# A change to a kernel

A Trainium2 kernel in Tile. Each change is traced through the code before it is run; then its result is given, and at the end why.

## The inputs

From the reference program:

~~~python
D_MODEL = 2048
BATCH = 1
SEQ = 512
DEPTH = 1
CHUNK = 64
N_META = 16
FRONT_PAD = CHUNK - N_META
Q_BLOCK = 128
EPS = 1e-6
RET_WIDTH = D_MODEL // 2
RET_DV = 128
RET_HEADS = RET_WIDTH // RET_DV
RET_DK = 128
RET_QK = RET_HEADS * RET_DK
DIFF_WIDTH = D_MODEL // 2
DIFF_DH = 64
DIFF_DV = 2 * DIFF_DH
DIFF_HEADS = DIFF_WIDTH // DIFF_DV
DIFF_QK = DIFF_HEADS * 2 * DIFF_DH
MIX_WIDTH = RET_WIDTH + DIFF_WIDTH
IN_SIZES = [RET_QK, RET_QK, RET_WIDTH, RET_WIDTH, DIFF_QK, DIFF_QK, DIFF_WIDTH, DIFF_WIDTH]
IN_WIDTH = sum(IN_SIZES)
kernel_name = 'hymba_retention_diffattn_chunk_causal'
_drawn_inputs = setup_inputs
def setup_inputs(seed: int = 0) -> dict:
    key = jax.random.key(seed)
    ks = jax.random.split(key, 13)
    f32 = jnp.float32
    return {
        'x': jax.random.normal(ks[0], (BATCH, SEQ, D_MODEL), f32),
        'meta_tokens': jax.random.normal(ks[1], (N_META, D_MODEL), f32),
        'norm_g': 1.0 + 0.01 * jax.random.normal(ks[2], (DEPTH, D_MODEL), f32),
        'w_in': jax.random.normal(ks[3], (DEPTH, D_MODEL, IN_WIDTH), f32) * D_MODEL ** -0.5,
        'w_out': jax.random.normal(ks[4], (DEPTH, MIX_WIDTH, D_MODEL), f32) * MIX_WIDTH ** -0.5,
        'ret_norm_g': 1.0 + 0.01 * jax.random.normal(ks[5], (DEPTH, RET_WIDTH), f32),
        'diff_norm_g': 1.0 + 0.01 * jax.random.normal(ks[6], (DEPTH, DIFF_WIDTH), f32),
        'lambda_q1': 0.1 * jax.random.normal(ks[7], (DEPTH, DIFF_DH), f32),
        'lambda_k1': 0.1 * jax.random.normal(ks[8], (DEPTH, DIFF_DH), f32),
        'lambda_q2': 0.1 * jax.random.normal(ks[9], (DEPTH, DIFF_DH), f32),
        'lambda_k2': 0.1 * jax.random.normal(ks[10], (DEPTH, DIFF_DH), f32),
        'final_norm_g': 1.0 + 0.01 * jax.random.normal(ks[11], (D_MODEL,), f32),
    }
def setup_inputs(seed=0):
    import zlib
    import numpy as np
    out = dict(_drawn_inputs(seed))
    spreads = {}
    factors = {'norm_g': 5.747,
     'ret_norm_g': 55.812,
     'diff_norm_g': 64.0,
     'lambda_q1': 26.864,
     'lambda_k1': 41.952,
     'lambda_q2': 28.925,
     'lambda_k2': 43.862,
     'final_norm_g': 33.7}
    for name, (base, spread) in spreads.items():
        noise = np.random.default_rng([zlib.crc32(name.encode()), seed]).standard_normal(out[name].shape)
        drawn = base * np.exp(spread * noise) if base else spread * noise
        out[name] = __import__('jax').numpy.asarray(drawn.astype(out[name].dtype))
    for name, factor in factors.items():
        out[name] = (out[name] * factor).astype(out[name].dtype)
    return out
~~~

## The kernel

This version passes the check below. Parts that the changes do not touch are left out, as marked.

~~~python
from contextlib import ExitStack
import concourse.bass as bass
import concourse.tile as tile
from concourse import mybir
from concourse.masks import make_identity
from concourse._compat import with_exitstack
F32 = mybir.dt.float32
F32R = mybir.dt.float32r
BF16 = mybir.dt.bfloat16
AF = mybir.ActivationFunctionType
ALU = mybir.AluOpType
AX = mybir.AxisListType
P = 128
D = 2048
KT = D // P
SEQ = 512
# ... lines 17 to 22 stand in the diff
LAM_INIT = 0.2
OUT_GAIN = 0.8
K_SCALE = float(128.0 ** -0.5)
OMAX = float(2.0 ** 64 * (1.0 - 2.0 ** -23))
QMAX = float(2.0 ** 119 * (1.0 - 2.0 ** -20))
OFFSETS = {n: 1024 * i for i, n in enumerate(("rq", "rk", "rv", "rg", "dq", "dk", "dv", "dg"))}
@with_exitstack
def hymba_kernel(ctx: ExitStack, tc: tile.TileContext, x, meta, norm_g, w_in, w_out, g_ret, g_diff,
                 lam_vecs, final_g, dist_tab, decay_tab, out):
    nc = tc.nc
# ... lines 33 to 39 stand in the diff
    dr = ctx.enter_context(tc.tile_pool(name="dr", bufs=3, space=bass.MemoryType.DRAM))
    def f(t):
        return t.bitcast(F32)
    def pj(name):
        return ps.tile([P, 512], F32, tag="pj", bufs=3, name=name)
    def pm(name):
# ... lines 46 to 99 stand in the diff
        return parts
    def split_piece(i):
# ... lines 102 to 128 stand in the diff
    nc.sync.dma_start(out=gcol[:, HEADS:], in_=g_diff)
# ... lines 130 to 142 stand in the diff
    vec.tensor_copy(ones, ones32)
# ... lines 144 to 151 stand in the diff
    parts_x = [sm.tile([P, 3], F32, tag="pt4", name=f"parts_x{j}") for j in range(4)]
# ... lines 153 to 160 stand in the diff
            act.activation(jk, t, AF.Square, accum_out=to)
        else:
            vec.tensor_tensor_reduce(jk, t, t, op0=ALU.mult, op1=ALU.add, scale=1.0, scalar=0.0, accum_out=to)
    def row_rstd(j):
        ss = sm.tile([P, 1], F32, tag="ss", name=f"ss_x{j}")
        vec.reduce_sum(ss, parts_x[j][:, :used[j]], axis=AX.X)
# ... lines 167 to 173 stand in the diff
            vec.tensor_scalar(t, t, rstd_x[j][:, 0:1], None, op0=ALU.mult)
    first = pd("first")
    idle = pj("idle")
    def warm(n):
        for i in range(n):
            pe.transpose(idle[:, :P], ident, ident)
    def meta_rows():
        n = 4 * META
        jk = ap.tile([4 * META, 512], BF16, tag="p1_2", name="jk_m")
        part = sm.tile([P, 1], F32, tag="pt1", bufs=1, name="part_m")
        vec.tensor_tensor_reduce(jk, mt, mt, op0=ALU.mult, op1=ALU.add, scale=1.0, scalar=0.0,
                                 accum_out=part[:n])
# ... lines 186 to 191 left out
        yield
        vec.tensor_scalar(mt, mt, ss[:n, 0:1], None, op0=ALU.mult)
        pt = first[:, 0, :4 * n].rearrange("p (k n) -> p k n", n=n)
        for k in range(4):
            pe.transpose(pt[:, k, :], mt[:, k * P:(k + 1) * P], ident[:n, :n])
        yield
        um = ap.tile([P, 4, 4, META], F32, tag="p1_0", name="um")
# ... lines 199 to 208 stand in the diff
            bank = pd(f"ut_{i}_{s}")[:, 0, :] if (i, s) == (0, 3) else pm(f"ut_{i}_{s}")
# ... lines 210 to 252 stand in the diff
        m = meta_rows()
        warm(14)
        row_squares(0, 0, 8, act)
        next(m)
        next(m)
# ... lines 258 to 328 left out
        for s in range(9):
# ... lines 330 to 334 left out
            if s == 3:
                prefetch(6)
            if s > 0:
# ... lines 338 to 344 stand in the diff
    nc.sync.dma_start(out=dist, in_=dist_tab)
    neglam = cst.tile([P, 1], F32, name="neglam")
    def make_lambda():
        lp = sm.tile([P, 2, DH], F32, tag="lp", bufs=1, name="lp")
        lsum = sm.tile([P, 2], F32, tag="lsum", bufs=1, name="lsum")
        vec.tensor_tensor(out=lp, in0=lv[:, 0::2, :], in1=lv[:, 1::2, :], op=ALU.mult)
        vec.reduce_sum(lsum, lp, axis=AX.X)
        act.activation(lsum, lsum, AF.Exp)
        vec.tensor_tensor(out=neglam, in0=lsum[:, 0:1], in1=lsum[:, 1:2], op=ALU.subtract)
        vec.tensor_scalar(neglam, neglam, LAM_INIT, -1.0, op0=ALU.add, op1=ALU.mult)
        vec.tensor_scalar(gcol[:, HEADS:], gcol[:, HEADS:], OUT_GAIN, None, op0=ALU.mult)
    SK = 80
    zero = ap.tile([P, SEQ], F32, tag="p1_3", name="zero")
    vec.memset(zero, 0.0)
    v_st = {c: cst.tile([SK, P], F32R, name=f"v_st{c}") for c in "rd"}
    p_st = {"r": cst.tile([SK, 64], F32R, name="p_str"), "d": cst.tile([SK, SEQ], F32R, name="p_std")}
    for t in (*v_st.values(), *p_st.values()):
        vec.tensor_copy(t, zero[:SK, :t.shape[-1]])
    def stack_p(t, src):
# ... lines 364 to 370 stand in the diff
        sq = ap.tile([P, L], F32, tag="s2k", bufs=4, name=f"sq_{nm}")[:, :SEQ]
        sr = ap.tile([P, L], F32, tag="s2k", bufs=4, name=f"sr_{nm}")[:, :SEQ]
        act.activation(sq[:DH], oc[:DH], AF.Square, scale=0.5)
        act.activation(sr[:DH], oc[DH:], AF.Square, scale=0.5)
        vec.tensor_tensor(out=sq[:DH], in0=sq[:DH], in1=sr[:DH], op=ALU.add)
        sh = ap.tile([P, SEQ], F32R, tag="r2k", bufs=4, name=f"sh_{nm}")
        act.copy(out=sh[:DH], in_=sq[:DH])
        vec.tensor_tensor(out=sh[DH:], in0=sq[:DH], in1=f(sh[:DH]), op=ALU.subtract)
# ... lines 379 to 381 left out
        act.copy(out=sq[0:1, :], in_=ms[0:1, :])
# ... lines 383 to 389 left out
        pool.tensor_tensor(out=rc, in0=rc, in1=mc, op=ALU.mult)
        rd = dr.tile([P, 4], F32, tag="rd", name=f"rd_{nm}")
        nc.sync.dma_start(out=rd, in_=rc)
        bc = ap.tile([P, L], F32, tag="s2k", bufs=4, name=f"bc_{nm}")[:, :SEQ]
        nc.sync.dma_start(out=bc, in_=rd.rearrange("p j -> (p j)").rearrange("(o n) -> o n", o=1)
# ... lines 395 to 405 stand in the diff
            n = P if j < 4 else META
            pe.transpose(vp[:n, j, :], vT[:, starts[j]:starts[j] + n], ident)
        if centre:
            mu = sm.tile([P, 5], F32, tag="mu", name=f"mu_{nm}")
            vec.reduce_sum(mu[:, 0:4], vp[:, 0:4, :], axis=AX.X)
            vec.reduce_sum(mu[:META, 4:5], vp[:META, 4, :], axis=AX.X)
            vec.tensor_scalar(mu[:, 0:4], mu[:, 0:4], -1.0 / P, None, op0=ALU.mult)
# ... lines 413 to 417 left out
            src, m4 = vp[:META, 4, :], mu[:META, 4:5]
# ... lines 419 to 421 left out
        else:
            act.copy(out=vh, in_=vp[:, 0:4, :])
            vec.tensor_tensor(out=vl, in0=vp[:, 0:4, :], in1=f(vh), op=ALU.subtract)
            src = vp[:META, 4, :]
# ... lines 426 to 433 left out
    def ret_task(h, T):
        nm = f"r{h}"
        tab = ap.tile([P, 576], F32, tag="tab", name=f"tab{h}")
        nc.sync.dma_start(out=tab, in_=decay_tab[h])
        vh, vl = v_rows(T["rv"], nm, True)
        qh, ql = T["rq"]
        kh, kl = T["rk"]
        po = None
        t0s = [0, 64, 192, 320, 448]
        prev = None
        for i in range(6):
            if i < 5:
                n = P if i < 4 else META
                t0 = t0s[i]
                w = SEQ - t0
                off = 64 if i == 0 else 0
                s = pm(f"s_{nm}_{i}")
                kc = slice(i * P, i * P + n)
                acc3(s[:n, :w], kh[:, kc], kl[:, kc], qh[:, t0:], ql[:, t0:], True, True)
                pf = ap.tile([P, L], F32, tag="s2k", bufs=4, name=f"pf_{nm}_{i}")
                vec.tensor_tensor(out=pf[:n, :w], in0=s[:n, :w], in1=tab[:n, off:off + w], op=ALU.mult)
                if i < 4:
                    ph = ap.tile([P, SEQ], F32R, tag="r2k", bufs=4, name=f"ph_{nm}_{i}")
                    pl = ap.tile([P, SEQ], F32R, tag="r2k", bufs=4, name=f"pl_{nm}_{i}")
                    act.copy(out=ph[:, :w], in_=pf[:, :w])
                    vec.tensor_tensor(out=pl[:, :w], in0=pf[:, :w], in1=f(ph[:, :w]), op=ALU.subtract)
                else:
                    ph = pl = None
                    stack_p(p_st["r"], pf[:n, :w])
                cur = (t0, w, ph, pl)
            if prev is not None:
                if po is None:
                    po = pm(f"o_{nm}")
                t0, w, ph, pl = prev
                if i < 5:
                    acc3(po[:, t0:], vh[:, i - 1, :], vl[:, i - 1, :], ph[:, :w], pl[:, :w], i == 1, False)
                else:
                    pe.matmul(po[:, t0:], v_st["r"], p_st["r"], start=False, stop=True)
            prev = cur
            yield
        yield from finish(po, h, T, "rg", nm)
    def diff_task(h, T):
        nm = f"d{h}"
        vh, vl = v_rows(T["dv"], nm, False)
        slope = 2.0 ** -(h + 1)
        qs = T["dq"]
        ks = T["dk"]
        aa = []
        for b in range(4):
            w = 2 * 72 + P * b
            zz = sm.tile([P, 2], F32, tag="zz", name=f"zz_{nm}_{b}")
            pp = []
            for s in range(2):
                if b < 3:
                    sp = pm(f"s_{nm}_{b}_{s}")[:, :w]
# ... lines 489 to 491 left out
                else:
                    sp = pd(f"s_{nm}_{b}_{s}")[:, :, :HL]
                    for i in range(2):
                        for q in range(2):
                            pe.matmul(sp[:, q, :], qs[s][:, b * P:(b + 1) * P], ks[s][i][:, q * HL:(q + 1) * HL],
                                      start=i == 0, stop=i == 1)
                    shape = lambda t: t.rearrange("p (a b) -> p a b", b=HL)
# ... lines 499 to 505 stand in the diff
                vec.tensor_scalar(mx, mx, -slope, None, op0=ALU.mult)
                act.activation(p, p, AF.Exp, bias=mx, scale=slope, accum_out=zz[:, s:s + 1])
                pp.append(p)
                if b == 3 and s == 0:
                    yield
            rr = sm.tile([P, 2], F32, tag="rr", name=f"rr_{nm}_{b}")
            vec.reciprocal(rr, zz)
            vec.tensor_tensor(out=rr[:, 1:2], in0=rr[:, 1:2], in1=neglam, op=ALU.mult)
            vec.tensor_scalar(pp[1], pp[1], rr[:, 1:2], None, op0=ALU.mult)
            vec.scalar_tensor_tensor(pp[0], pp[0], rr[:, 0:1], pp[1], op0=ALU.mult, op1=ALU.add)
            aa.append(pp[0])
            yield
        tiles = [(META, 0, 0, 4), (P, 16, 0, 0), (P, 144, P, 1), (P, 272, 2 * P, 2), (P, 400, 3 * P, 3)]
        po = None
        prev = None
        for i in range(6):
# ... lines 522 to 528 left out
                    ah = ap.tile([P, SEQ], F32R, tag="r2k", bufs=4, name=f"ah_{nm}_{i}")
                    al = ap.tile([P, SEQ], F32R, tag="r2k", bufs=4, name=f"al_{nm}_{i}")
# ... lines 531 to 536 left out
            if prev is not None:
                if po is None:
                    po = pm(f"o_{nm}")
# ... lines 540 to 545 left out
            yield
        yield from finish(po, HEADS + h, T, "dg", nm)
    tasks = []
    def step():
        for t in list(tasks):
            try:
# ... lines 552 to 660 stand in the diff
    for ci, (n0, nw) in enumerate(chunks):
        last = ci == len(chunks) - 1
        np_ = nw * KT // 1024
        kpp = 1024 // nw
        if ci == 0:
            po = [pj("y0_0"), pj("y0_1"), pj("y0_2"), pm("y0_3")]
        elif ci == 1:
            d2 = pd("y1")
            po = [d2[:, 0, :], d2[:, 1, :], pm("y1_2"), pm("y1_3")]
        elif ci == 2:
            po = [pj("y2_0"), pj("y2_1"), pj("y2_2"), pm("y2_3")]
        elif ci == 3:
            d2 = pd("y3")
            po = [d2[:, 0, :], d2[:, 1, :], pm("y3_2"), pm("y3_3")]
        else:
            po = [pj("y4_0"), pj("y4_1"), pj("y4_2"), pm("y4_3")]
        def mms(k, wh, wl, toks, start, stop):
            for t in toks:
# ... lines 679 to 685 stand in the diff
            g0 = n0 % 512
            vec.tensor_tensor(out=dst, in0=dst, in1=fg[n0 // 512][:, g0:g0 + nw], op=ALU.mult)
            if ci == len(chunks) - 2:
                vec.reduce_sum(pre[:, t:t + 1], ssq[:, t, :ci + 1], axis=AX.X)
                vec.tensor_scalar(pre[:, t:t + 1], pre[:, t:t + 1], 1.0 / D, EPS, op0=ALU.mult, op1=ALU.add)
        if not last:
# ... lines 692 to 698 stand in the diff
                if ci == 0 and i == np_ - 1:
                    turns.reverse()
                for kk, k in turns:
                    last_k = k == (HEADS - 1 if ci == 0 else KT - 1)
# ... lines 703 to 717 stand in the diff
            prefetch(pi + np_)
            wt = [loaded.pop(pi + i) for i in range(np_)]
            for t in range(4):
                for k in range(KT):
                    mms(k, *wt[k // kpp](k % kpp), [t], k == 0, k == KT - 1)
                evac(t)
                rs = sm.tile([P, 1], F32, tag="ss", name=f"rs_{t}")
                pool.tensor_scalar(rs, ssq[:, t, ci:ci + 1], 1.0 / D, pre[:, t:t + 1], op0=ALU.mult, op1=ALU.add)
# ... lines 726 to 732 stand in the diff
                        act.activation(rows, rows, AF.Copy, scale=rs[:, 0:1])
                    (act if b == D else nc.sync).dma_start(out=out[t * P:(t + 1) * P, a:b], in_=rows)
        pi += np_
# ... lines 736 to 748 left out
def layout(inp):
# ... lines 750 to 754 left out
    arrays = [
# ... lines 756 to 763 left out
        ("final_g", a("final_norm_g").reshape(1, D)),
# ... lines 765 to 767 left out
    return [(n, np.ascontiguousarray(v)) for n, v in arrays]
def kernel(**inputs):
# ... lines 770 to 776 stand in the diff
        args.append(nc.dram_tensor(f"in_{n}_dram", v.shape, mybir.dt.from_np(v.dtype), kind="ExternalInput").ap())
    args.append(nc.dram_tensor("out_0_dram", (SEQ, D), mybir.dt.from_np(np.dtype("float32")),
# ... lines 779 to 783 left out
~~~

## The check

Each version is built for the chip and then run in the instruction-level simulator with its race detector on. The run must end, and the outputs must be finite and agree with the reference within bounds. A version can fail by a data race, a semaphore race, a deadlock, NaN or inf, wrong values, a read of memory that it has not written, or a refusal by the build. The simulator fills memory that was never written with NaN and refuses most reads of bytes that still belong to an earlier tile. Tile gives a tile its slot at its first write; tiles of one tag take their slots in the order in which the code first writes them, while other ready work may be reordered; a deadlock over slots is found when the kernel is built. The race detector takes semaphore waits and drains, with what follows from them, as order. Queue order serves between TensorE's matmuls and transposes, except in the row-tile case below; on another engine it does not order a compute instruction's write after an earlier compute instruction's read, whatever the distance. It also counts as data races, when nothing orders them, two engines on one PSUM bank and 32-partition quadrant, reads included; two matmuls from different row tiles of one tiling mode into one bank and quadrant; and two Pool instructions in which different Q7 cores both read or both write the same 16 partitions, the cores being counted from each operand's start partition. A wait on an engine's compute instruction covers its earlier compute instructions. Most reads of SBUF or PSUM bytes last written under another tensor's name are refused, padding included.

## Change 1, to the kernel above

~~~diff
--- before.py
+++ after.py
@@ -17,6 +17,8 @@
 META = 16
 L = META + SEQ
 HL = L // 2
+HM = META // 2
+HS = SEQ // 2
 HEADS = 8
 DH = 64
 EPS = 1e-6
@@ -33,7 +35,7 @@
     vec, act, pe, pool = nc.vector, nc.scalar, nc.tensor, nc.gpsimd
     cst = ctx.enter_context(tc.tile_pool(name="cst", bufs=1))
     big = ctx.enter_context(tc.tile_pool(name="big", bufs=1))
-    wp = ctx.enter_context(tc.tile_pool(name="wp", bufs=3))
+    wp = ctx.enter_context(tc.tile_pool(name="wp", bufs=2))
     ap = ctx.enter_context(tc.tile_pool(name="ap", bufs=1))
     sm = ctx.enter_context(tc.tile_pool(name="sm", bufs=4))
     ps = ctx.enter_context(tc.tile_pool(name="ps", bufs=1, space=bass.MemoryType.PSUM))
@@ -46,54 +48,46 @@
         return ps.tile([P, 512], F32, tag="m", bufs=3, name=name)
     def pd(name):
         return ps.tile([P, 2, 512], F32, tag="sd", bufs=1, name=name)
-    order = [("rv", "rq", "rk", "rg", "dv", "dq", "dk", "dg")] * (HEADS - 1)
-    order.append(("dv", "dq", "dk", "dg", "rv", "rq", "rk", "rg"))
     pieces = []
     w_in_t, w_out_t = (w.rearrange("(k p) n -> p k n", p=P) for w in (w_in, w_out))
-    for h in range(HEADS):
-        for name in order[h]:
-            c0 = OFFSETS[name] + h * P
-            for half in range(2):
-                pieces.append((w_in_t[:, half * 8:half * 8 + 8, c0:c0 + P], P))
+    def w_piece(name, h, half):
+        c0 = OFFSETS[name] + h * P
+        return w_in_t[:, half * 8:half * 8 + 8, c0:c0 + P]
+    for name in ("rv", "rq", "rk", "rg"):
+        for half in range(2):
+            pieces.append((w_piece(name, 0, half), P))
     OUT0 = len(pieces)
-    pairs = [slice(k, k + 2) for k in (0, 2, 4, 8, 10, 12)] + [slice(6, 15, 8), slice(7, 16, 8)]
+    kpairs = [slice(k, k + 2) for k in (0, 2, 4, 8, 10, 12)] + [slice(6, 15, 8), slice(7, 16, 8)]
     chunks = [(0, 512), (512, 512), (1024, 512), (1536, 256), (1792, 256)]
     for n0, nw in chunks:
         n = 1024 // nw
-        for ks in pairs if n0 == 0 else [slice(k, k + n) for k in range(0, KT, n)]:
+        for ks in kpairs if n0 == 0 else [slice(k, k + n) for k in range(0, KT, n)]:
             pieces.append((w_out_t[:, ks, n0:n0 + nw], nw))
     loaded = {}
     state = {"n": 0}
     raws = {}
+    def raw_tile(src, nw, nm):
+        r = wp.tile([P, 1024], F32, tag="wr", bufs=5, name=nm)
+        nc.sync.dma_start(out=r.rearrange("p (k n) -> p k n", n=nw), in_=src)
+        return r
     def load_raw(upto):
         for i in range(len(raws), min(upto, len(pieces))):
             src, nw = pieces[i]
-            if i == 3:
-                raws[i] = [ap.tile([P, SEQ], F32, tag=t, name=f"wr{i}_{t}") for t in ("sgr", "sgd")]
-                for j, r in enumerate(raws[i]):
-                    nc.sync.dma_start(out=r.rearrange("p (k n) -> p k n", n=nw),
-                                      in_=src[:, j * 4:j * 4 + 4, :])
-                continue
-            r = wp.tile([P, 1024], F32, tag="wr", name=f"wr{i}")
-            nc.sync.dma_start(out=r.rearrange("p (k n) -> p k n", n=nw), in_=src)
-            raws[i] = [r[:, :512], r[:, 512:]]
-            if i >= 4:
-                raws[i] = [r]
+            raws[i] = raw_tile(src, nw, f"wr{i}")
     def split(raw, hi, lo, eng=vec):
         act.copy(out=hi, in_=raw)
         eng.tensor_tensor(out=lo, in0=raw, in1=f(hi), op=ALU.subtract)
     def place(i):
         nw = pieces[i][1]
-        if i < 2 or i == len(pieces) - 4:
-            parts = [(ap.tile([P, 512], F32R, tag="r2k", bufs=4, name=f"wh{i}_{j}"),
-                      ap.tile([P, 512], F32R, tag=("vh", "vl")[i % 2], bufs=2, name=f"wl{i}_{j}")) for j in range(2)]
-        elif i == 2:
-            parts = [[ap.tile([P, L], F32R, tag=f"{t}{j}", name=f"w{i}_{t}{j}")[:, :512] for t in ("dkh", "dkl")]
-                     for j in range(2)]
+        if i < 4:
+            c = big.tile([P, 2, 1024], F32R, tag=("s3h", "s3l", "s4h", "s4l")[i], name=f"wc{i}")
+            parts = [(c[:, 0, j:j + 512], c[:, 1, j:j + 512]) for j in (0, 512)]
+        elif i == len(pieces) - 4:
+            parts = [[ap.tile([P, 512], F32R, tag="r2k", bufs=4, name=f"w{t}{i}_{j}") for t in "hl"] for j in range(2)]
+        elif i == len(pieces) - 3:
+            parts = [(vbuf[j][0], vbuf[j][1]) for j in range(2)]
         else:
-            hi, lo = (wp.tile([P, 1024], F32R, tag=t, name=f"{t}{i}") for t in ("wh", "wl"))
-            n = 1024 // len(raws[i])
-            parts = [(hi[:, j:j + n], lo[:, j:j + n]) for j in range(0, 1024, n)]
+            parts = [[wp.tile([P, 1024], F32R, tag=t, name=f"{t}{i}") for t in ("wh", "wl")]]
         kp = 1024 // nw // len(parts)
         views = [[t.rearrange("p (k n) -> p k n", n=nw) for t in p] for p in parts]
         loaded[i] = lambda k: [t[:, k % kp, :] for t in views[k // kp]]
@@ -102,27 +96,29 @@
         parts = place(i)
         n = 1024 // len(parts)
         for j, (hi, lo) in enumerate(parts):
-            split(raws[i][j] if len(raws[i]) == len(parts) else raws[i][0][:, j * n:(j + 1) * n], hi, lo)
+            split(raws[i][:, j * n:(j + 1) * n], hi, lo)
     def prefetch(upto):
-        load_raw(upto)
+        load_raw(upto + 1)
         while state["n"] < min(upto, len(pieces)):
             split_piece(state["n"])
             state["n"] += 1
     def piece(i):
-        prefetch(i + 3)
+        prefetch(i + 2)
         return loaded.pop(i)
-    xt = big.tile([P, 4, D], F32, tag="mix", name="xt")
+    xt = [big.tile([P, D], F32, tag=t, name=f"xt_{t}") for t in ("s1h", "s1l", "s2h", "s2l")]
     mt = ap.tile([4 * META, 512], F32, tag="s2k", bufs=4, name="mt")
     def load_x(j, q):
         sl = slice(q * 1024, (q + 1) * 1024)
-        nc.sync.dma_start(out=xt[:, j, sl], in_=x[j * P:(j + 1) * P, sl])
+        nc.sync.dma_start(out=xt[j][:, sl], in_=x[j * P:(j + 1) * P, sl])
     load_x(0, 0)
     nc.sync.dma_start(out=mt, in_=meta)
     load_x(0, 1)
     load_x(1, 0)
     load_x(1, 1)
+    gn = cst.tile([P, KT], F32, name="gn")
+    nc.sync.dma_start(out=gn, in_=norm_g)
     load_raw(4)
-    lv = cst.tile([P, 4, DH], F32, name="lv")
+    lv = ap.tile([P, 4, DH], F32, tag="tab", name="lv")
     nc.sync.dma_start(out=lv.rearrange("p a d -> p (a d)"), in_=lam_vecs.broadcast_to([P, 4 * DH]))
     gcol = cst.tile([P, 2 * HEADS], F32, name="gcol")
     nc.sync.dma_start(out=gcol[:, :HEADS], in_=g_ret)
@@ -130,13 +126,11 @@
     for j in (2, 3):
         load_x(j, 0)
         load_x(j, 1)
-    load_raw(6)
+    load_raw(5)
     ident = cst.tile([P, P], F32, name="ident")
     make_identity(nc, ident)
     mhalf = cst.tile([P, 4], F32, name="mhalf")
     pool.memset(mhalf, -0.5)
-    gn = cst.tile([P, KT], F32, name="gn")
-    pool.dma_start(out=gn, in_=norm_g)
     ones32 = ap.tile([P, P], F32, tag="p1_1", name="ones32")
     vec.memset(ones32, 1.0 / P)
     ones = cst.tile([P, P], F32R, name="ones")
@@ -144,8 +138,13 @@
     sel = cst.tile([4 * META, 4, META], F32, name="sel")
     for q in range(4):
         vec.reduce_sum(sel[:, q, :], ident[:4 * META, :4 * META].rearrange("p (q t) -> p t q", t=META), axis=AX.X)
-    uh = big.tile([P, KT, L], F32R, tag="uh", name="uh")
-    ul = big.tile([P, KT, L], F32R, tag="ul", name="ul")
+    ua = [big.tile([P, KT, HL], F32R, tag=f"a{t}", name=f"ua{t}") for t in "hl"]
+    uc = [big.tile([P, 8, HL], F32R, tag=f"c{t}", name=f"uc{t}") for t in "hl"]
+    ud = [big.tile([P, 8, HL], F32R, tag=f"d{t}", name=f"ud{t}") for t in "hl"]
+    def u_at(lo, kt, half):
+        if half == 0:
+            return ua[lo][:, kt, :]
+        return (uc, ud)[kt // 8][lo][:, kt % 8, :]
     def rsqrt_rows(r, n, nm):
         pool.tensor_scalar(r[:n], r[:n], 1.0 / D, EPS, op0=ALU.mult, op1=ALU.add)
         pool.tensor_tensor(out=r[:n], in0=r[:n], in1=mhalf[:n, 0:1], op=ALU.pow)
@@ -153,8 +152,8 @@
     used = [0] * 4
     rstd_x = {}
     def row_squares(j, c0, c1, eng):
-        t = xt[:, j, c0 * P:c1 * P]
-        jk = ap.tile([P, 1024], BF16, tag=("p2", "p2", "dq0", "dq1")[j], bufs=2 if j < 2 else 1, name=f"jk_x{j}_{c0}")[:, :(c1 - c0) * P]
+        t = xt[j][:, c0 * P:c1 * P]
+        jk = ap.tile([P, 1024], BF16, tag=("p2", "p1_3", "rqh", "rql")[j], name=f"jk_x{j}_{c0}")[:, :(c1 - c0) * P]
         to = parts_x[j][:, used[j]:used[j] + 1]
         used[j] += 1
         if eng is act:
@@ -167,7 +166,7 @@
         rsqrt_rows(ss, P, f"x{j}")
         rstd_x[j] = ss
     def scale_rows(j, c0, c1, eng):
-        t = xt[:, j, c0 * P:c1 * P]
+        t = xt[j][:, c0 * P:c1 * P]
         if eng is act:
             act.activation(t, t, AF.Copy, scale=rstd_x[j][:, 0:1])
         else:
@@ -199,10 +198,15 @@
         g = gn.rearrange("p (q k o) -> p k q o", k=4, o=1).broadcast_to([P, 4, 4, META])
         vec.tensor_tensor(out=um, in0=pt.rearrange("p k (q t) -> p k q t", t=META), in1=g, op=ALU.mult)
         src = um.rearrange("p k q t -> p q k t")
-        hi, lo = (u[:, :, :META].rearrange("p (q k) t -> p q k t", k=4) for u in (uh, ul))
-        act.copy(out=hi, in_=src)
+        ends = []
+        for u, qs, m0 in ((ua, slice(0, 4), 0), (uc, slice(0, 2), HM), (ud, slice(2, 4), HM)):
+            hi, lo = (t[:, :, :HM].rearrange("p (q k) t -> p q k t", k=4) for t in u)
+            ends.append((src[:, qs, :, m0:m0 + HM], hi, lo))
+        for s_, hi, lo in ends:
+            act.copy(out=hi, in_=s_)
         yield
-        vec.tensor_tensor(out=lo, in0=src, in1=f(hi), op=ALU.subtract)
+        for s_, hi, lo in ends:
+            vec.tensor_tensor(out=lo, in0=s_, in1=f(hi), op=ALU.subtract)
     groups = {}
     def turn(i, s, j):
         if j == 0:
@@ -210,43 +214,39 @@
             groups[i, s] = bank.rearrange("p (k n) -> p k n", k=2)
         for k in range(2):
             c = 2 * s + k
-            pe.transpose(groups[i, s][:, k, j * P:(j + 1) * P], xt[:, 2 * i + j, c * P:(c + 1) * P], ident)
+            pe.transpose(groups[i, s][:, k, j * P:(j + 1) * P], xt[2 * i + j][:, c * P:(c + 1) * P], ident)
     def u_hi(i, s):
         for k in range(2):
             kt = 2 * s + k
-            act.activation(uh[:, kt, span_u(i)], groups[i, s][:, k, :], AF.Copy, scale=gn[:, kt:kt + 1])
+            act.activation(u_at(0, kt, i)[:, HM:], groups[i, s][:, k, :], AF.Copy, scale=gn[:, kt:kt + 1])
     def u_lo(i, s):
         for k in range(2):
             kt = 2 * s + k
-            vec.scalar_tensor_tensor(ul[:, kt, span_u(i)], groups[i, s][:, k, :], gn[:, kt:kt + 1],
-                                     f(uh[:, kt, span_u(i)]), op0=ALU.mult, op1=ALU.subtract)
-    def span_u(i):
-        return slice(META + 2 * P * i, META + 2 * P * (i + 1))
-    def products(o, kt, get, which, span, first, last):
-        a, b = span
+            vec.scalar_tensor_tensor(u_at(1, kt, i)[:, HM:], groups[i, s][:, k, :], gn[:, kt:kt + 1],
+                                     f(u_at(0, kt, i)[:, HM:]), op0=ALU.mult, op1=ALU.subtract)
+    def products(o, kt, get, which, half, keys, first, last):
         w_ = get(kt % 8)[which == 2]
-        u_ = (uh, ul, uh)[which]
-        pe.matmul(o, w_, u_[:, kt, a:b], start=first, stop=last)
+        u_ = u_at(which == 1, kt, half)
+        pe.matmul(o, w_, u_ if keys else u_[:, HM:], start=first, stop=last)
     def first_two():
         pv = [pj("pj_rv0_0")[:, :HL], pj("pj_rv0_1")[:, :HL]]
         pq = pj("pj_rq0_0")
-        outs = [pv, [pq[:, :HL - META], pq[:, HL - META:]]]
-        spans = [[(0, HL), (HL, L)], [(META, HL), (HL, L)]]
+        outs = [pv, [pq[:, :HS], pq[:, HS:]]]
         parts = {}
         gets = {}
         done = {}
         def run(i, half, s, which):
             for kt in (2 * s, 2 * s + 1):
                 n = done[i, half] = done.get((i, half), 0) + 1
-                products(outs[i][half], kt, gets[2 * i + kt // 8], which, spans[i][half], n == 1, n == 3 * KT)
+                products(outs[i][half], kt, gets[2 * i + kt // 8], which, half, i == 0, n == 1, n == 3 * KT)
         def w_hi(i, j):
             if j == 0:
                 parts[i] = place(i)
                 gets[i] = loaded.pop(i)
-            act.copy(out=parts[i][j][0], in_=raws[i][j])
+            act.copy(out=parts[i][j][0], in_=raws[i][:, j * 512:j * 512 + 512])
         def w_lo(i, j, eng):
             hi, lo = parts[i][j]
-            eng.tensor_tensor(out=lo, in0=raws[i][j], in1=f(hi), op=ALU.subtract)
+            eng.tensor_tensor(out=lo, in0=raws[i][:, j * 512:j * 512 + 512], in1=f(hi), op=ALU.subtract)
         def w_split(i, j, eng):
             w_hi(i, j)
             w_lo(i, j, eng)
@@ -338,7 +338,7 @@
                 for i in range(2):
                     for which in (0, 2, 1):
                         run(i, 1, s - 1, which)
-        return [(pv[0], 0, HL), (pv[1], HL, L)], [(pq, META, L)]
+        return pv, [pq[:, :HS], pq[:, HS:]]
     with tc.manual_schedule():
         outs_rv, outs_rq = first_two()
     dist = cst.tile([P, L], F32, name="dist")
@@ -364,7 +364,9 @@
         act.copy(out=t[0:META], in_=src)
         act.copy(out=t[64:64 + META], in_=src)
         vec.tensor_tensor(out=t[32:32 + META], in0=src, in1=f(t[0:META]), op=ALU.subtract)
-    mix = {"f": big.tile([P, 2 * HEADS, SEQ], F32, tag="mix", name="mixf")}
+    spilled = {}
+    heads_mix = {}
+    vbuf = []
     def finish(po, col, T, gate, nm):
         oc = ap.tile([P, L], F32, tag="s2k", bufs=4, name=f"oc_{nm}")[:, :SEQ]
         vec.tensor_scalar(oc, po, OMAX, -OMAX, op0=ALU.min, op1=ALU.max)
@@ -395,11 +397,20 @@
                           .broadcast_to([P, SEQ]))
         yield
         vec.tensor_tensor(out=oc, in0=oc, in1=bc, op=ALU.mult)
-        vec.scalar_tensor_tensor(mix["f"][:, col, :], oc, gcol[:, col:col + 1], T[gate], op0=ALU.mult, op1=ALU.mult)
+        vec.scalar_tensor_tensor(oc, oc, gcol[:, col:col + 1], T[gate], op0=ALU.mult, op1=ALU.mult)
+        if col in heads_mix:
+            hi, lo = heads_mix[col]
+        else:
+            hi, lo = (ap.tile([P, SEQ], F32R, tag="r2k", bufs=4, name=f"mx{t}_{nm}") for t in "hl")
+        act.copy(out=hi, in_=oc)
+        vec.tensor_tensor(out=lo, in0=oc, in1=f(hi), op=ALU.subtract)
+        if col not in heads_mix:
+            spilled[col] = dr.tile([P, 2, SEQ], F32, tag=f"mx{col}", bufs=1, name=f"mx{col}")
+            for j, t in enumerate((hi, lo)):
+                nc.sync.dma_start(out=spilled[col][:, j, :], in_=f(t))
     def v_rows(vT, nm, centre):
         vp = pd(f"vp_{nm}").rearrange("p a b -> p (a b)")[:, :640].rearrange("p (j e) -> p j e", e=P)
-        vh = ap.tile([P, 4, P], F32R, tag="vh", bufs=2, name=f"vh_{nm}")
-        vl = ap.tile([P, 4, P], F32R, tag="vl", bufs=2, name=f"vl_{nm}")
+        vh, vl = (t.rearrange("p (j e) -> p j e", e=P) for t in vbuf[nm[0] == "d"])
         vs = v_st[nm[0]]
         starts = [0, 128, 256, 384, 512] if centre else [16, 144, 272, 400, 0]
         for j in range(5):
@@ -499,7 +510,7 @@
                 if s == 0:
                     p = ap.tile([P, w], F32, tag=f"p1_{b}", name=f"p_{nm}_{b}_{s}")
                 else:
-                    p = ap.tile([P, L], F32, tag="p2", bufs=2, name=f"p_{nm}_{b}_{s}")[:, :w]
+                    p = ap.tile([P, L], F32, tag="p2", name=f"p_{nm}_{b}_{s}")[:, :w]
                 mx = sm.tile([P, 1], F32, tag="mx", name=f"mx_{nm}_{b}_{s}")
                 vec.tensor_tensor_reduce(shape(p), shape(dist[:, 384 - P * b:]), sp, op0=ALU.add, op1=ALU.max,
                                          scale=1.0, scalar=-3e38, accum_out=mx)
@@ -552,109 +563,231 @@
                 next(t)
             except StopIteration:
                 tasks.remove(t)
-    def project(pi, keys, nm):
-        outs = [pj(f"pj_{nm}_0")] + ([pj(f"pj_{nm}_1")] if keys else [])
-        spans = [(0, HL), (HL, L)] if keys else [(META, L)]
-        outs = [o[:, :b - a] for o, (a, b) in zip(outs, spans)]
+    def key_parts(t, half):
+        return ((t[:, half * HM:half * HM + HM], slice(0, HM)),
+                (t[:, META + half * HS:META + half * HS + HS], slice(HM, HL)))
+    def both_parts(t):
+        return ((t[:, :META].rearrange("p (a b) -> p a b", b=HM), slice(0, HM)),
+                (t[:, META:].rearrange("p (a b) -> p a b", b=HS), slice(HM, HL)))
+    def new_key(name, nm):
+        return [ap.tile([P, L], F32R, tag=name + t, name=f"{nm}{t}") for t in "hl"]
+    def put_key(hl, parts, src):
+        for dst, cols in parts:
+            d, sv = dst(hl[0]), src(cols)
+            act.activation(d, sv, AF.Copy, scale=K_SCALE)
+            vec.scalar_tensor_tensor(dst(hl[1]), sv, K_SCALE, f(d), op0=ALU.mult, op1=ALU.subtract)
+    def new_query(name, nm):
+        return [ap.tile([P, SEQ], F32R, tag="rq" + t, name=f"{nm}_{t}") for t in "hl"]
+    def put_rq(hl, half, src):
+        hi, lo = (t[:, half * HS:half * HS + HS] for t in hl)
+        act.copy(out=hi, in_=src)
+        vec.tensor_tensor(out=lo, in0=src, in1=f(hi), op=ALU.subtract)
+    def put_dq(ts, half, src, h):
+        c = DH ** -0.5 * 2.0 ** (h + 1)
+        for s, t in enumerate(ts):
+            sv = src[s * DH:(s + 1) * DH]
+            hi, lo = (t[a:a + DH, half * HS:half * HS + HS] for a in (0, DH))
+            act.activation(hi, sv, AF.Copy, scale=c)
+            vec.scalar_tensor_tensor(lo, sv, c, f(hi), op0=ALU.mult, op1=ALU.subtract)
+    def put_dk(src):
+        for s in range(2):
+            t1, t2 = kbuf[:, 2 * s, :], kbuf[:, 2 * s + 1, :]
+            for (d1, cols), (d2, _) in zip(both_parts(t1[:DH]), both_parts(t2[:DH])):
+                sv = src[s * DH:(s + 1) * DH, :, cols]
+                act.copy(out=d1, in_=sv)
+                vec.tensor_tensor(out=d2, in0=sv, in1=f(d1), op=ALU.subtract)
+            for t in (t1, t2):
+                nc.sync.dma_start(out=f(t[DH:]), in_=f(t[:DH]))
+        return [(kbuf[:, 2 * s, :], kbuf[:, 2 * s + 1, :]) for s in range(2)]
+    def project(pi, keys, nm, between):
+        outs = [pj(f"pj_{nm}_{i}")[:, :HL if keys else HS] for i in range(2)]
         for half in range(2):
             get = piece(pi + half)
             for kt in range(half * 8, half * 8 + 8):
                 for which in range(3):
-                    for o, sp in zip(outs, spans):
-                        products(o, kt, get, which, sp, kt == 0 and which == 0, kt == KT - 1 and which == 2)
-            if half == 0:
-                step()
-        return [(o, a, b) for o, (a, b) in zip(outs, spans)]
-    def to_vT(outs, nm):
-        vT = ap.tile([P, L], F32, tag="vT", name=f"vT_{nm}")
-        for o, a, b in outs:
-            act.copy(out=vT[:, a:b], in_=o)
-        return vT
-    def to_gate(outs, tag, nm):
-        (o, a, b), = outs
-        sg = ap.tile([P, SEQ], F32, tag=tag, name=f"sg_{nm}")
-        act.activation(sg, o, AF.Silu)
-        return sg
-    heads_mix = []
-    def split_mix(k):
-        hi, lo = heads_mix[k]
-        act.copy(out=hi, in_=mix["f"][:, k, :])
-        vec.tensor_tensor(out=lo, in0=mix["f"][:, k, :], in1=f(hi), op=ALU.subtract)
-    def early_mix():
-        for k, tags in enumerate((("dkh0", "dkl0"), ("dkh1", "dkl1"), ("dq0", "dq1"))):
-            w = SEQ if tags[0] == "dq0" else L
-            heads_mix.append([ap.tile([P, w], F32R, tag=t, name=f"mix_{t}")[:, :SEQ] for t in tags])
-            split_mix(k)
-    pi = 0
+                    for i, o in enumerate(outs):
+                        products(o, kt, get, which, i, keys, kt == 0 and which == 0, kt == KT - 1 and which == 2)
+            between()
+        return outs
+    sums = {}
+    def sums_of_u():
+        for i in range(1, 5):
+            sums[i] = [big.tile([P, 8, HL], F32R, tag=f"s{i}{t}", name=f"s{i}{t}") for t in "hl"]
+        for k in range(0, 8, 2):
+            sl = slice(k, k + 2)
+            def whole(name, u, ks, tag, bufs=1):
+                t = ap.tile([P, 2, HL], F32, tag=tag, bufs=bufs, name=f"{name}_{k}")
+                pool.tensor_tensor(out=t, in0=f(u[0][:, ks, :]), in1=f(u[1][:, ks, :]), op=ALU.add)
+                return t
+            def out(i, t):
+                act.copy(out=sums[i][0][:, sl, :], in_=t)
+                vec.tensor_tensor(out=sums[i][1][:, sl, :], in0=t, in1=f(sums[i][0][:, sl, :]), op=ALU.subtract)
+            c = whole("fc", uc, sl, "s2k", 4)
+            d = whole("fd", ud, sl, "s2k", 4)
+            vec.tensor_tensor(out=d, in0=c, in1=d, op=ALU.add)
+            out(1, d)
+            a1 = whole("fa", ua, sl, "p1_3")
+            vec.tensor_tensor(out=d, in0=d, in1=a1, op=ALU.subtract)
+            out(2, d)
+            a2 = whole("fb", ua, slice(8 + k, 10 + k), "p2")
+            vec.tensor_tensor(out=c, in0=a1, in1=c, op=ALU.subtract)
+            out(3, c)
+            vec.tensor_tensor(out=a2, in0=a2, in1=d, op=ALU.subtract)
+            out(4, a2)
+            yield
+    pair_list = []
     for h in range(HEADS):
-        T = {}
-        for name in order[h]:
-            nm = f"{name}{h}"
-            keys = name[1] in "vk"
-            if h == HEADS - 1 and name == "rg":
-                early_mix()
-            if pi == 0:
-                outs = outs_rv
-            elif pi == 2:
-                outs = outs_rq
+        ps_ = [("rv", "rk"), ("rq", "rg"), ("dv", "dk"), ("dq", "dg")]
+        ps_ = ps_[2:] if h == 0 else ps_[2:] + ps_[:2] if h == HEADS - 1 else ps_
+        pair_list += [(h, *p_) for p_ in ps_]
+    ORDER = ("P3", "P7", "P1", "P6", "P2", "P5", "P4")
+    raw_w = {}
+    split_w = {}
+    def load_pair(n):
+        if n < len(pair_list) and n not in raw_w:
+            h, ka, kb = pair_list[n]
+            raw_w[n] = {b: raw_tile(w_piece(k, h, half), P, f"{b}_{n}")
+                        for b, k, half in (("b22", kb, 1), ("b12", kb, 0), ("b11", ka, 0), ("b21", ka, 1))}
+    def prepare(i):
+        n, j = divmod(i, 7)
+        if n >= len(pair_list):
+            return
+        load_pair(n)
+        w, pn = raw_w[n], ORDER[j]
+        key = {"P3": "b22", "P7": "b22", "P1": "b11", "P6": "b22", "P2": "b21", "P5": "b12", "P4": "b21"}[pn]
+        hl = [wp.tile([P, 1024], F32R, tag=t, name=f"{t}_{n}_{pn}") for t in ("wh", "wl")]
+        split(w[key], *hl)
+        split_w[i] = [t.rearrange("p (k n) -> p k n", n=P) for t in hl]
+        if pn == "P3":
+            vec.tensor_tensor(out=w["b22"], in0=w["b22"], in1=w["b12"], op=ALU.subtract)
+        elif pn == "P1":
+            vec.tensor_tensor(out=w["b22"], in0=w["b22"], in1=w["b11"], op=ALU.add)
+            pool.tensor_tensor(out=w["b12"], in0=w["b12"], in1=w["b11"], op=ALU.subtract)
+        elif pn == "P2":
+            pool.tensor_tensor(out=w["b21"], in0=w["b21"], in1=w["b22"], op=ALU.subtract)
+    def product(i, o, keys, add=False):
+        pn = ORDER[i % 7]
+        wh, wl = split_w.pop(i)
+        u = {"P1": [t[:, :8] for t in ua], "P2": [t[:, 8:] for t in ua], "P4": ud,
+             "P3": sums[4], "P5": sums[1], "P6": sums[2], "P7": sums[3]}[pn]
+        c0 = 0 if keys else HM
+        for w_, lo, kt in [(wh, lo, kt) for kt in range(8) for lo in range(2)] + [(wl, 0, kt) for kt in range(8)]:
+            pe.matmul(o, w_[:, kt, :], u[lo][:, kt, c0:], start=not add and w_ is wh and kt == 0 and lo == 0,
+                      stop=w_ is wl and kt == 7, skip_group_check=add)
+    def run_pair(n, T):
+        h, ka, kb = pair_list[n]
+        keys = ka[1] == "v"
+        w = HL if keys else HS
+        nm = f"{ka}{kb}{h}"
+        i0 = 7 * n
+        def snap(o, tag, dst=None):
+            t = dst if dst is not None else ap.tile([P, HL], F32, tag=tag, name=f"{tag}_{nm}")[:, :w]
+            act.copy(out=t, in_=o)
+            return t
+        def add(dst, x, y, eng=vec):
+            eng.tensor_tensor(out=dst, in0=x, in1=y, op=ALU.add)
+        def run(j, o, more=False):
+            prepare(i0 + j + 1)
+            product(i0 + j, o, keys, more)
+        s37 = ap.tile([P, 2, HL], F32, tag="s37", name=f"s37_{nm}")[:, :, :w]
+        p3 = pj(f"p3_{nm}")[:, :w]
+        run(0, p3)
+        snap(p3, None, s37[:, 0, :])
+        step()
+        v = pj(f"v_{nm}")[:, :w]
+        run(1, v)
+        snap(v, None, s37[:, 1, :])
+        x = pj(f"x_{nm}")[:, :w]
+        run(2, x)
+        s1 = snap(x, "s1")
+        load_pair(n + 1)
+        step()
+        y = pj(f"y_{nm}")[:, :w]
+        run(3, y)
+        su2, su25 = (ap.tile([P, HL], F32, tag=t, name=f"{t}_{nm}")[:, :w] for t in ("su2", "su25"))
+        add(su2, s1, y)
+        run(4, x, True)
+        if keys:
+            vT = ap.tile([P, L], F32, tag="vT", name=f"vT_{nm}")
+            T[ka] = vT
+            for d, cols in key_parts(vT, 0):
+                act.copy(out=d, in_=x[:, cols])
+        else:
+            T[ka] = new_query(ka, f"{ka}{h}")
+            (put_rq(T[ka], 0, x) if ka == "rq" else put_dq(T[ka], 0, x, h))
+        step()
+        run(5, y, True)
+        add(su25, s1, y)
+        if ka in ("rq", "dq"):
+            T[kb] = ap.tile([P, SEQ], F32, tag="sg" + kb[0], name=f"sg_{kb}{h}")
+            for half in range(2):
+                add(T[kb][:, half * HS:half * HS + HS], su25, s37[:, half, :], pool)
+            act.activation(T[kb], T[kb], AF.Silu)
+        else:
+            for half in range(2):
+                add(s37[:, half, :], su25, s37[:, half, :], pool)
+            if kb == "rk":
+                T[kb] = new_key(kb, f"{kb}{h}")
+                for (d1, cols), (d2, _) in zip(*(both_parts(t) for t in T[kb])):
+                    act.activation(d1, s37[:, :, cols], AF.Copy, scale=K_SCALE)
+                    vec.scalar_tensor_tensor(d2, s37[:, :, cols], K_SCALE, f(d1), op0=ALU.mult, op1=ALU.subtract)
             else:
-                outs = project(pi, keys, nm)
-            pi += 2
-            if name in ("rv", "dv"):
-                T[name] = to_vT(outs, nm)
-            elif name in ("rg", "dg"):
-                T[name] = to_gate(outs, "sg" + name[0], nm)
-            elif name in ("rq", "rk"):
-                w = L if keys else SEQ
-                hi = ap.tile([P, w], F32R, tag=name + "h", name=f"{nm}h")
-                lo = ap.tile([P, w], F32R, tag=name + "l", name=f"{nm}l")
-                for o, a, b in outs:
-                    sl = slice(a, b) if keys else slice(0, SEQ)
-                    if keys:
-                        act.activation(hi[:, sl], o, AF.Copy, scale=K_SCALE)
-                        vec.scalar_tensor_tensor(lo[:, sl], o, K_SCALE, f(hi[:, sl]), op0=ALU.mult, op1=ALU.subtract)
-                    else:
-                        act.copy(out=hi[:, sl], in_=o)
-                        vec.tensor_tensor(out=lo[:, sl], in0=o, in1=f(hi[:, sl]), op=ALU.subtract)
-                T[name] = (hi, lo)
-            elif name == "dq":
-                (o, a, b), = outs
-                c = DH ** -0.5 * 2.0 ** (h + 1)
-                T[name] = []
-                for s in range(2):
-                    t = ap.tile([P, SEQ], F32R, tag=f"dq{s}", name=f"{nm}_{s}")
-                    src = o[s * DH:(s + 1) * DH]
-                    act.activation(t[:DH], src, AF.Copy, scale=c)
-                    vec.scalar_tensor_tensor(t[DH:], src, c, f(t[:DH]), op0=ALU.mult, op1=ALU.subtract)
-                    T[name].append(t)
-            else:
-                T[name] = []
-                for s in range(2):
-                    t1 = ap.tile([P, L], F32R, tag=f"dkh{s}", name=f"{nm}h_{s}")
-                    t2 = ap.tile([P, L], F32R, tag=f"dkl{s}", name=f"{nm}l_{s}")
-                    for o, a, b in outs:
-                        src = o[s * DH:(s + 1) * DH]
-                        act.copy(out=t1[:DH, a:b], in_=src)
-                        act.copy(out=t1[DH:, a:b], in_=src)
-                        vec.tensor_tensor(out=t2[:DH, a:b], in0=src, in1=f(t1[:DH, a:b]), op=ALU.subtract)
-                        vec.tensor_tensor(out=t2[DH:, a:b], in0=src, in1=f(t1[DH:, a:b]), op=ALU.subtract)
-                    T[name].append((t1, t2))
-            if pi == 8:
-                make_lambda()
-            if name == "rk":
-                tasks.append(ret_task(h, T))
-            if name == "dk":
-                tasks.append(diff_task(h, T))
-            step()
-    mh = big.tile([P, KT, SEQ], F32R, tag="uh", name="mh")
-    ml = big.tile([P, KT, SEQ], F32R, tag="ul", name="ml")
-    early = len(heads_mix)
-    for k in range(early, KT):
-        heads_mix.append((mh[:, k, :], ml[:, k, :]))
+                T[kb] = put_dk(s37)
+        run(6, v, True)
+        if keys:
+            for d, cols in key_parts(vT, 1):
+                add(d, su2[:, cols], v[:, cols])
+        else:
+            add(su2, su2, v)
+            (put_rq(T[ka], 1, su2) if ka == "rq" else put_dq(T[ka], 1, su2, h))
+        if ka == "rq":
+            tasks.append(ret_task(h, T))
+        if ka == "dq":
+            tasks.append(diff_task(h, T))
+        step()
+    T = {}
+    T["rv"] = ap.tile([P, L], F32, tag="vT", name="vT_rv0")
+    for half in range(2):
+        for d, cols in key_parts(T["rv"], half):
+            act.copy(out=d, in_=outs_rv[half][:, cols])
+    T["rq"] = new_query("rq", "rq0")
+    for half in range(2):
+        put_rq(T["rq"], half, outs_rq[half])
+    su = sums_of_u()
+    outs = project(4, True, "rk0", lambda: next(su))
+    T["rk"] = new_key("rk", "rk0")
+    for half in range(2):
+        for (d1, cols), (d2, _) in zip(*(key_parts(t, half) for t in T["rk"])):
+            act.activation(d1, outs[half][:, cols], AF.Copy, scale=K_SCALE)
+            vec.scalar_tensor_tensor(d2, outs[half][:, cols], K_SCALE, f(d1), op0=ALU.mult, op1=ALU.subtract)
+    load_pair(0)
+    outs = project(6, False, "rg0", lambda: next(su))
+    T["rg"] = ap.tile([P, SEQ], F32, tag="sgr", name="sg_rg0")
+    for half in range(2):
+        act.activation(T["rg"][:, half * HS:half * HS + HS], outs[half], AF.Silu)
+    kbuf = big.tile([P, 4, L], F32R, tag="ch", name="kbuf")
+    vbuf_t = big.tile([P, 4, SEQ], F32R, tag="cl", name="vbuf")
+    vbuf += [[vbuf_t[:, 2 * i + j, :] for j in range(2)] for i in range(2)]
+    make_lambda()
+    tasks.append(ret_task(0, T))
+    prepare(0)
+    for n in range(len(pair_list)):
+        if n and pair_list[n][0] != pair_list[n - 1][0]:
+            T = {}
+        run_pair(n, T)
+    def mix_tiles(tag, n):
+        return [big.tile([P, n, SEQ], F32R, tag=tag + t, name=f"mix_{tag}{t}") for t in "hl"]
+    for tag, n, ks in (("s4", 4, (0, 1, 2, 3)), ("s3", 4, (4, 5, 6, 7)), ("s2", 4, (8, 9, 10, 11)), ("a", 4, (12, 13, 14, 15))):
+        hl = mix_tiles(tag, n)
+        for j, k in enumerate(ks):
+            heads_mix[k] = [t[:, j, :] for t in hl]
+    for ks in kpairs:
+        for k in list(range(KT))[ks]:
+            if k in spilled:
+                for j, t in enumerate(heads_mix[k]):
+                    nc.sync.dma_start(out=f(t), in_=spilled[k][:, j, :])
     pi = OUT0
-    fg = [ap.tile([P, 512], F32, tag=t, name=f"fg_{t}") for t in ("rqh", "rql", "rkh", "rkl")]
-    for q in range(4):
-        nc.sync.dma_start(out=fg[q], in_=final_g[:, q * 512:(q + 1) * 512].broadcast_to([P, 512]))
+    fg = []
     ssq = cst.tile([P, 4, 8], F32, name="ssq")
     pre = cst.tile([P, 4], F32, name="pre")
     hr = None
@@ -679,7 +812,7 @@
                 acc3(po[t][:, :nw], *(m[:, t * P:(t + 1) * P] for m in heads_mix[k]),
                      wh, wl, start, stop)
         def evac(t):
-            dst = hr[:, t, n0:n0 + nw]
+            dst = hr[t][:, n0:n0 + nw]
             vec.tensor_tensor(out=dst, in0=dst, in1=po[t][:, :nw], op=ALU.add)
             jk = ap.tile([P, L], F32, tag="s2k", bufs=4, name=f"jk_{ci}_{t}")
             act.activation(jk[:, :nw], dst, AF.Square, accum_out=ssq[:, t, ci:ci + 1])
@@ -692,7 +825,7 @@
             for i in range(np_):
                 get = piece(pi + i)
                 if ci == 0:
-                    ks = list(range(KT))[pairs[i]]
+                    ks = list(range(KT))[kpairs[i]]
                 else:
                     ks = range(i * kpp, i * kpp + kpp)
                 turns = list(enumerate(ks))
@@ -703,15 +836,16 @@
                     if ci == 0:
                         while last_k and tasks:
                             step()
-                        if k >= early:
-                            split_mix(k)
                     mms(k, *get(kk), range(4), k == 0, last_k)
                     if ci == 0:
                         step()
             if ci == 0:
-                hr = big.tile([P, 4, D], F32, tag="mix", name="hr")
+                hr = [big.tile([P, D], F32, tag=t, name=f"hr_{t}") for t in ("s1h", "s1l", "dh", "dl")]
                 for t in range(4):
-                    nc.sync.dma_start(out=hr[:, t, :], in_=x[t * P:(t + 1) * P, :])
+                    nc.sync.dma_start(out=hr[t], in_=x[t * P:(t + 1) * P, :])
+                fg += [ap.tile([P, 512], F32, tag=t, name=f"fg_{t}") for t in ("rqh", "rql", "rkh", "rkl")]
+                for q in range(4):
+                    nc.sync.dma_start(out=fg[q], in_=final_g[:, q * 512:(q + 1) * 512].broadcast_to([P, 512]))
             for t in range(4):
                 evac(t)
         else:
@@ -726,7 +860,7 @@
                 pool.tensor_tensor(out=rs, in0=rs, in1=mhalf[:, 0:1], op=ALU.pow)
                 cuts = (0, 1152, D) if t < 3 else (0, 512, 1152, D)
                 for a, b in zip(cuts, cuts[1:]):
-                    rows = hr[:, t, a:b]
+                    rows = hr[t][:, a:b]
                     if b < D:
                         vec.tensor_scalar(rows, rows, rs[:, 0:1], None, op0=ALU.mult)
                     else:
@@ -770,7 +904,7 @@
     import numpy as np
     import concourse.bacc as bacc
     from concourse.bass_utils import run_bass_kernel_spmd
-    nc = bacc.Bacc("TRN2", target_bir_lowering=False, num_devices=1)
+    nc = bacc.Bacc("TRN2", target_bir_lowering=False, num_devices=1, dynamic_dma_scratch_size=1024)
     feed, args = {}, []
     for n, v in layout(inputs):
         feed[f"in_{n}_dram"] = v
~~~

### Trace

1. Hunks in order.
 - Constants HM=8 and HS=256. `wp` goes to bufs=2, and tag `wr` gets bufs=5.
 - `pieces` keeps 8 input pieces plus 32 output pieces. `place` moves to tags s3/s4, r2k and `vbuf`.
 - `xt` is split over s1/s2, `gn` is loaded on the sync queue, and `lv` moves to tag `tab`.
 - `uh/ul` become `ua` (a), `uc` (c) and `ud` (d), reached through `u_at`.
 - `finish` writes hi/lo into `heads_mix` or a DRAM spill. `v_rows` uses the fixed `vbuf`. Tag p2 drops to one slot.
 - `sums_of_u`, `prepare`, `product` and `run_pair` implement a seven-product scheme with `kbuf` and PSUM tag `pj`.
 - The last head's order changes, mix tiles are reloaded, and `hr` and `fg` move. `dynamic_dma_scratch_size=1024`.

2. Algebra. Are the seven products right? `sums_of_u` gives S1=c+d, S2=S1-a1, S3=a1-c and S4=a2-S2. `prepare` turns b22 into b22-b12 after P3, then adds b11 after P1. It turns b12 into b12-b11, and b21 into b21 minus the new b22. So P4 is negated, and `v` = P7-P4. `x` = P1+P2, `su2` = P1+P6 and `su25` = P1+P6+P5. The four blocks are x, su25+P3, su2+v and su25+P7, which are correct. The `start=False` adds into `x`, `y` and `v` continue on columns that the first group's start cleared and then wrote. The bits stay set, as the Trainium skill's PSUM page states. Closed.

3. `pj` has 3 slots. p3, v and x fill them, and y takes p3's slot after the snap. The next pair's p3 takes x's slot. Closed.

4. Weights. `piece(7)` calls `prefetch(9)`, so output piece 8 holds one `wh/wl` pair through all the pairs. `prepare(i+1)` then waits for product i's slot; product i needs only its own split, so it proceeds. Raw piece 9 holds one `wr` slot, leaving four for each pair; b11, b22, b12 and b21 come free in turn at the later `prepare` calls. Closed.

5. SBUF bytes.
 - big: a 33792, c 16896, d 16896, s1..s4 67584; sum 135168.
 - wp: 20480+16384 = 36864.
 - ap: s2k 8448, r2k 8192, p1_0..3 1024+1088+1600+2112, p2 2112, tab 2304, rq 4096, rk 4224, vT 2112, sg 4096, s37 2112, s1/su2/su25 3168; sum 46688.
 - cst: about 7072. sm: 1344 from visible tags.
 Total is 227136, against 229376-1024 = 228352 if the scratch is counted per partition. That leaves 1216. Left-out small tags such as `rc` and `mc` are unknown, so this is close but not shown to overflow.

6. Pool operands: `whole`, the `pool` adds and the weight updates all read and write SBUF from partition 0. The skill's bar on GpSimd in PSUM is not touched. `put_dk` fills kbuf[DH:] by DMA from kbuf[:DH], written just before. Closed.

7. Task pacing. `run_pair` calls `step()` after runs 0, 2, 4 and 6. A diff task advances as follows: d1 b=0, d2 b=1, d3 b=2, d4 b=3 s=0 (`if b == 3 and s == 0: yield`), d5 b=3 s=1, d6..d11 for i=0..5, d12 the start of `finish`. For ordinary heads, 1+4+4+3 = 12 advances come before the next `put_dk`. Closed for those.

8. Last head: `ps_[2:] + ps_[:2]` places dv/dk of head 7 directly after dq/dg of head 6. Diff 6 has d1 at its append, then d2, d3 and d4 inside head 7's dv pair, and `put_dk` follows before the fourth step. Question: does d5 still read head 6's keys? It reads `ks[1]` = kbuf[:, 2:4], already rewritten in code order with head 7's keys. Tile orders this faithfully, so the scores of block b=3 s=1 are wrong.

9. The same place for `vbuf[1]`: at the end of the dq pair of head 7, diff 6 reaches d9 (i=3), then diff 7's first advance runs `v_rows` and overwrites `vbuf[1]`. At d10 and d11 diff 6 still multiplies by vh/vl, now head 7's rows. Finite wrong values follow if the kernel builds.

10. PSUM tag `m` has 3 slots. Diff 7 gets d1 at its append, d2..d5 in rv/rk, d6..d8 in rq/rg, and at the last step d9 together with r1 of ret 7. Its `po` = `pm("o_d7")` is first written at d7 and read only by `oc` at d12.

11. Then ci=0 runs `mms` for k=0 over `range(4)`, first writing `pm("y0_3")`, which is held until the evacuation of chunk 0. The next step gives d10 and r2: `s_r7_1` takes the third slot and frees it after pf, then `o_r7` takes it. After k=1 the step gives d11 and r3, and r3 asks `pm` for `s_r7_2`. The held tiles are o_d7, y0_3 and o_r7, so there is no slot.

12. Can a slot come free? y0_3 needs every k, ret 7's included. o_r7 needs the remaining ret score tiles. o_d7 needs `vec.tensor_scalar(oc, po, ...)` at d12. Question: may `oc_d7` run ahead? `oc` and `pf` share tag `s2k`, and `pf_r7_2` is written in r3, before d12 in the code. Tiles of one tag are first written in code order, so oc_d7 waits for pf_r7_2, that for s_r7_2, and that for o_d7's release by oc_d7. The cycle is closed.

13. Does the old pacing avoid it? There each projection made two steps, so d9/r1 fell at the end of rk and d11/r3 at the end of rg, before y0_3 was written. The first step of chunk 0 was then d12, which read o_d7 ahead of r4's score tile. The new order delays ret 7 and diff 7 relative to chunk 0 by two steps, which creates the cycle. Hidden lines of the diff loop could only add holders or delay d12.

14. Remaining places: `hr` on s1/dh follows the last P5 and P4 reads, and pieces 36 and 37 use r2k and vbuf after the tasks end. No earlier failure appears there.

15. Ranking. The slot cycle over `m` and `s2k` is met at build time. The overwritten kbuf and vbuf of head 6 would give wrong values only in a run. The forecast is a deadlock found by the build, with wrong values as the fallback.

Verdict before the run: it deadlocks (chance of passing: 4 in 100).

### Result

The version deadlocked.

~~~text
DeadlockException: Deadlock detected!
Tile fg_rkh_10778 (needed by I-10782, InstDMACopy from kernel.py::848) is waiting for a slot of tag 'rkh' of pool 'ap' (bufs=1); all of that tag's slots are held by rk7h_9997.
Tile fg_rkl_10779 (needed by I-10783, InstDMACopy from kernel.py::848) is waiting for a slot of tag 'rkl' of pool 'ap' (bufs=1); all of that tag's slots are held by rk7l_9998.
Tile fg_rqh_10776 (needed by I-10780, InstDMACopy from kernel.py::848) is waiting for a slot of tag 'rqh' of pool 'ap' (bufs=1); all of that tag's slots are held by rq7_h_10246.
Tile fg_rql_10777 (needed by I-10781, InstDMACopy from kernel.py::848) is waiting for a slot of tag 'rql' of pool 'ap' (bufs=1); all of that tag's slots are held by rq7_l_10247.
Tile s_r7_2_10463 (needed by I-10464, InstMatmult from kernel.py::442) is waiting for a slot of tag 'm' of pool 'ps' (bufs=3); all of that tag's slots are held by o_d7_10183, o_r7_10444, y0_3_10406.
Tile wh17_10805 (needed by I-10807, InstTensorCopy from kernel.py::78) is waiting for a slot of tag 'wh' of pool 'wp' (bufs=2); all of that tag's slots are held by wh15_10710, wh16_10740.
Tile wr22_10923 (needed by I-10924, InstDMACopy from kernel.py::71) is waiting for a slot of tag 'wr' of pool 'wp' (bufs=5); all of that tag's slots are held by wr17_10738, wr18_10803, wr19_10833, wr20_10863, wr21_10893.
If the tiles on a line above must be live at the same time, raise bufs= for their tag or give some of them another tag.
  line 914, in kernel: with tile.TileContext(nc, schedule_with_timeline_sim=True) as tc:
~~~

## Trying a fix

Steps 10 to 12 found it: `s_r7_2` waits while `o_d7`, `o_r7` and `y0_3` hold tag `m`. The `fg`, `wh17` and `wr22` lines follow. The last-head order also causes the stale-key overwrite of steps 8 and 9; chunk 0 must then drain column 15 last.

~~~diff
--- before.py
+++ after.py
@@ -639,5 +639,5 @@
     for h in range(HEADS):
         ps_ = [("rv", "rk"), ("rq", "rg"), ("dv", "dk"), ("dq", "dg")]
-        ps_ = ps_[2:] if h == 0 else ps_[2:] + ps_[:2] if h == HEADS - 1 else ps_
+        ps_ = ps_[2:] if h == 0 else ps_
         pair_list += [(h, *p_) for p_ in ps_]
     ORDER = ("P3", "P7", "P1", "P6", "P2", "P5", "P4")
@@ -830,8 +830,6 @@
                     ks = range(i * kpp, i * kpp + kpp)
                 turns = list(enumerate(ks))
-                if ci == 0 and i == np_ - 1:
-                    turns.reverse()
                 for kk, k in turns:
-                    last_k = k == (HEADS - 1 if ci == 0 else KT - 1)
+                    last_k = k == KT - 1
                     if ci == 0:
                         while last_k and tasks:
~~~

Ret 7 gets nine advances before chunk 0, so `o_r7` is read before `y0_3` is written; diff 7 then needs `o_d7` and one transient tile. Diff 6 finishes with `kbuf` and `vbuf[1]` before head 7 rewrites them. Column 15 comes last, after the drain. No space is added. Left-out `finish` lines, and the new inputs of `put_dk` and `put_dq` in different quadrants, could hide a second fault. Chance of passing: 77 in 100.

The patched version passed the check.

The pass confirms that the patched order has no slot cycle and gives right values; it was not run on a chip. The patch cures the fault and gives up the order diff before ret for head 7 and the reversed last turn. Two wordings need correcting. "stale-key overwrite": by the code of change 1, diff 6 would have read head 7's newer keys and rows. "must then drain column 15 last": whether the old turns would do rests on left-out `finish` lines.

## Why change 1 failed

The deciding rule is the stated Tile behaviour: three slots, each given at a first write, and first writes of one tag in code order. A long-held output may be taken only when the unfinished tasks can still get a slot. Before the change each projection made two steps and the diff task was appended after `dk`, with `dg` still to come, so the first step of chunk 0 read the diff output. The link through `s2k` is likely, since the message does not list that tag.

The second rule: a fixed tile such as `kbuf` or `vbuf` is rewritten in place in code order, so each reader of the old contents must come earlier in the code than the rewrite. Before the change every head had fresh key and row tiles from their tags.

On a chip. The build stops while the instructions are being ordered, so no program exists and nothing reaches a chip.

The trace in hindsight. Steps 10 to 12 decided it. Step 7 is true for the ordinary heads it names, and the patched version makes head 7 one of them.

Step 5 rested on left-out small tiles; the patched version adds no space and passed, so the space suffices.

The overwrite of steps 8 and 9 never ran, because the build stopped first. The patched version lacks it by code order: diff 6 makes its fifth advance, the last to read keys, and its eleventh, the last to read rows, before head 7 rewrites either.

To carry over. When a change alters task order or the number of `step()` calls, list which PSUM tiles of each tag are live when the next phase takes a long-held slot, and check that a slot remains for the tasks still running. Check also that each fixed buffer is read for the last time before the code rewrites it.
